# A change to a kernel

A Trainium2 kernel in Tile. Each change is traced through the code before it is run; then its result is given, and at the end why.

## The inputs

From the reference program:

~~~python
D_MODEL = 1024
BATCH = 1
SEQ = 512
DEPTH = 2
N_MIXERS = 2
N_HGRN_LAYERS = (DEPTH + 1) // 2
N_ATTN_LAYERS = DEPTH // 2
HGRN_EXPAND = 128
HGRN_HEADS = D_MODEL // HGRN_EXPAND
HGRN_KEY_DIM = HGRN_EXPAND
HGRN_VAL_DIM = D_MODEL // HGRN_HEADS
HGRN_QK_WIDTH = HGRN_HEADS * HGRN_KEY_DIM
HGRN_V_WIDTH = HGRN_HEADS * HGRN_VAL_DIM
HGRN_IN_WIDTH = 2 * HGRN_QK_WIDTH + 2 * HGRN_V_WIDTH
HGRN_CHUNK = 64
ATTN_HEAD_DIM = 128
DILATED_GROUPS = ((128, 1), (512, 4), (2048, 16))
HEADS_PER_GROUP = 4
N_GROUPS = len(DILATED_GROUPS)
ATTN_HEADS = HEADS_PER_GROUP * N_GROUPS
ATTN_WIDTH = ATTN_HEADS * ATTN_HEAD_DIM
ROPE_THETA = 10000.0
D_FF = ((8 * D_MODEL // 3 + 255) // 256) * 256
NORM_EPS = 1e-6
DEPTH_2 = 1
NSA_HEADS = 8
NSA_KV_GROUPS = 2
NSA_HPG = NSA_HEADS // NSA_KV_GROUPS
NSA_HEAD_DIM = 64
N_NSA_BRANCH = 3
CMP_LEN = 32
CMP_STRIDE = 16
CMP_HIDDEN = 128
SLC_LEN = 64
SLC_TOPK = 16
WINDOW = 512
Q_BLOCK = 128
FORCE_SCORE = 1.0e4
GLA_HEADS = 4
GLA_DK = 64
def setup_inputs(seed=0):
    out = dict(first_inputs(seed))
    for name, value in second_inputs(seed + 1).items():
        if name != "x":
            out[name + "_2"] = value
    return out
def setup_inputs(seed=0):
    import zlib
    import numpy as np
    out = dict(_drawn_inputs(seed))
    spreads = {}
    factors = {'hgrn_out_norm': 3.049,
     'norm_mix_2': 3.783,
     'cmp_pe_k_2': 8.0,
     'cmp_pe_v_2': 22.821,
     'gla_gate_b_2': 3.461,
     'gla_norm_2': 7.57,
     'norm_ffn_2': 12.243}
    for name, (base, spread) in spreads.items():
        noise = np.random.default_rng([zlib.crc32(name.encode()), seed]).standard_normal(out[name].shape)
        drawn = base * np.exp(spread * noise) if base else spread * noise
        out[name] = jnp.asarray(drawn.astype(out[name].dtype))
    for name, factor in factors.items():
        out[name] = (out[name] * factor).astype(out[name].dtype)
    return out
~~~

## The kernel

This version passes the check below. Parts that the changes do not touch are left out, as marked.

~~~python
from collections import deque
import numpy as np
import concourse.bass as bass
import concourse.tile as tile
from concourse import mybir
F32 = mybir.dt.float32
F32R = mybir.dt.float32r
U8 = mybir.dt.uint8
AF = mybir.ActivationFunctionType
ALU = mybir.AluOpType
AX = mybir.AxisListType
S = 512
D = 1024
KD = 8
FF = 22
FH = 11
NEG = -1e30
EPS = 1e-6
UNIT = 1024
VC = {}
_n = 0
for _name, _w in [
# ... lines 23 to 27 left out
NVEC = _n
CC = {}
_n = 0
for _name, _w in [
    ("ident", 128), ("lvl", 384), ("causal", 512), ("prev", 128), ("dil", 128), ("cadd", 128), ("cmul", 128), ("rsel", 4),
]:
    CC[_name] = (_n, _n + _w)
    _n += _w
NCONST = _n
GLA_O = 512 + 768 + 24
def nsa_rows():
    return np.concatenate([np.arange((e * 4 + j) * 64, (e * 4 + j) * 64 + 64) for j in range(4) for e in range(2)])
def weight_plan():
    plan = []
    def fm(name, ks, tiles, lead=1):
        out = []
        groups = [tiles[:lead]] + [[t] for t in tiles[lead:]]
        for grp in groups:
            for k in ks:
                for t in grp:
                    out.append((name, k, t))
        return out
    def cols(o, n=128):
        return np.arange(o, o + n)
    def ffn(name_in, name_down, name_up=None):
        out = []
        for half in range(2):
            tiles = []
            for i in range(FH):
                tiles.append(cols((half * FH + i) * 128))
                tiles.append(cols(FF * 128 + (half * FH + i) * 128))
            out += fm(name_in, range(KD), tiles, 2 if half == 0 else 1)
            out += fm(name_down, range(half * FH, half * FH + FH), [cols(m * 128) for m in range(8)], 2)
        return out
# ... lines 62 to 67 left out
    c += fm("hout", range(KD), [cols(m * 128) for m in range(8)], 4)
    plan.append(("hgrn", c))
    plan.append(("ffn0", ffn("fin0", "fdn0")))
    c = []
    for t in range(4):
        tiles = [cols(w * 1536 + (g * 4 + t) * 128) for g in range(3) for w in range(3)]
        c += fm("qkv", range(KD), tiles, 2 if t == 0 else 1)
    c += fm("aout", [4 * g + t for t in range(4) for g in (1, 2, 0)], [cols(m * 128) for m in range(8)], 4)
    plan.append(("attn", c))
    plan.append(("ffn1", ffn("fin1", "fdn1")))
    c = []
    o_kv = 512
# ... lines 80 to 87 left out
    tiles = [cols(o_kv), cols(o_kv + 128)]
# ... lines 89 to 94 left out
    tiles = [cols(o_kv + 256), cols(o_kv + 512)]
# ... lines 96 to 102 left out
    c += fm("wout2", range(KD), [cols(m * 128) for m in range(8)], 2)
    plan.append(("blk2", c))
    plan.append(("ffn2", ffn("fin2", "fdn2")))
    return plan
def plan_units(sec, chunks):
    units, cur, w = [], [], 0
    for i, ch in enumerate(chunks):
        n = len(ch[2])
        if w + n > UNIT or (sec == "hgrn" and w and i <= KD):
            units.append((cur, w))
            cur, w = [], 0
        cur.append(ch)
        w += n
    if cur:
        units.append((cur, w))
    return units
def key(x):
    t = getattr(x, "tensor", None)
    return (x[:].tensor if t is None else t).name
def is_ap(x):
    return hasattr(x, "rearrange")
class Clock:
    HOP = 0.4
    def __init__(self):
        self.free = {"pe": 0.0, "v": 0.0, "a": 0.0, "g": 0.0}
        self.written, self.read = {}, {}
    def ready(self, tiles):
        return max([0.0] + [self.written.get(key(t), (0.0, ""))[0] + self.HOP for t in tiles])
    def cost(self, eng, op, out, ins):
        n = 1
        for d in out.shape[1:]:
            n *= d
        if eng == "pe":
            if op == "transpose":
                return 0.107
            if ins[0].dtype == F32:
                return 2 * max(0.08, n * 0.000834)
            return n * 0.000417 if n >= 256 else max(0.08, n * 0.000834)
        if eng == "a":
            return 0.14 + n * 0.00083 if n > 16 else 0.1
# ... lines 143 to 147 left out
    def issue(self, eng, op, outs, ins):
        t = self.free[eng]
        def after(log, x):
            at, who = log.get(key(x), (0.0, eng))
            return at if who == eng else at + self.HOP
        for x in ins:
            t = max(t, after(self.written, x))
        for x in outs:
            t = max(t, after(self.written, x), after(self.read, x))
        t += self.cost(eng, op, outs[0], ins)
        self.free[eng] = t
# ... lines 159 to 161 left out
class Timed:
    def __init__(self, eng, name, clock):
        self.eng, self.name, self.clock = eng, name, clock
    def __getattr__(self, op):
        f = getattr(self.eng, op)
        def call(*args, **kw):
            r = f(*args, **kw)
            outs = [x for x in (kw.get("out"), kw.get("accum_out")) if x is not None]
            ins = [x for n, x in kw.items() if n not in ("out", "accum_out") and is_ap(x)]
            aps = [x for x in args if is_ap(x)]
            if kw.get("out") is None:
                outs.insert(0, aps.pop(0))
            self.clock.issue(self.name, op, outs, aps + ins)
            return r
        return call
class Weights:
    RAW, SPLIT = 3, 3
    def __init__(self, prog, ctx, aps):
        tc = prog.tc
        self.nc, self.v, self.a = tc.nc, prog.v, prog.a
        self.raw_p = ctx.enter_context(tc.tile_pool(name="w_raw", bufs=self.RAW))
        self.sp_p = ctx.enter_context(tc.tile_pool(name="w_split", bufs=self.SPLIT))
        self.units = []
        for sec, chunks in weight_plan():
            off = 0
            for cur, w in plan_units(sec, chunks):
                ap = aps[sec][off:off + 128 * w].rearrange("(p n) -> p n", p=128)
                self.units.append((ap, [len(c[2]) for c in cur], w))
                off += 128 * w
        self.n_dma = self.n_split = 0
        self.raw, self.split = {}, {}
        self.at, self.pos, self.idx = 0, 0, 0
        self.look = 1
    def ahead(self, i):
        while self.n_split < min(i + self.look, len(self.units)):
            u = self.n_split
            self.load(u + 1)
            w = self.units[u][2]
            raw = self.raw.pop(u)
            hi = self.sp_p.tile([128, UNIT], F32R, name="w_hi", tag="w_hi")
            lo = self.sp_p.tile([128, UNIT], F32R, name="w_lo", tag="w_lo")
            self.a.copy(hi[:, :w], raw[:, :w])
            self.v.tensor_sub(lo[:, :w], raw[:, :w], hi[:, :w].bitcast(F32))
            self.split[u] = (hi, lo)
            self.n_split += 1
        self.load(self.n_split + self.RAW - 1)
    def load(self, n):
        while self.n_dma < min(n, len(self.units)):
            u = self.n_dma
            ap, _, w = self.units[u]
            raw = self.raw_p.tile([128, UNIT], F32, name="w_raw", tag="w_raw")
            self.nc.sync.dma_start(raw[:, :w], ap)
            self.raw[u] = raw
            self.n_dma += 1
    def take(self, n):
        ap, widths, w = self.units[self.at]
        if self.idx == 0:
            self.split.pop(self.at - 1, None)
            self.ahead(self.at)
        assert widths[self.idx] == n, (self.at, self.idx, widths, n)
        hi, lo = self.split[self.at]
        r = hi[:, self.pos:self.pos + n], lo[:, self.pos:self.pos + n]
        self.idx += 1
        self.pos += n
        if self.idx == len(widths):
            self.at, self.idx, self.pos = self.at + 1, 0, 0
        return r
class Program:
    def __init__(self, tc, ctx, I, O, dbg=None):
        self.tc, self.nc, self.I, self.O = tc, tc.nc, I, O
# ... lines 232 to 236 left out
        PS = bass.MemoryType.PSUM
        self.const = ctx.enter_context(tc.tile_pool(name="const", bufs=1))
        self.p2 = ctx.enter_context(tc.tile_pool(name="p2", bufs=27))
        self.p4 = ctx.enter_context(tc.tile_pool(name="p4", bufs=26))
        self.small = ctx.enter_context(tc.tile_pool(name="small", bufs=24))
        self.ps_p = ctx.enter_context(tc.tile_pool(name="ps", bufs=8, space=PS))
        self.bg, self.hooks, self.evq = [], deque(), []
        self.after_norm = None
    def s2(self, name, shape=(128, 512), dt=F32):
        return self.p2.tile(list(shape), dt, name=name, tag="s2")
    def s4(self, name, shape=(128, 2, 512), dt=F32):
        return self.p4.tile(list(shape), dt, name=name, tag="s4")
    def pair(self, name):
        t = self.s4(name, dt=F32R)
        return t[:, 0], t[:, 1]
    def sm(self, name, shape=(128, 4)):
        return self.small.tile(list(shape), F32, name=name, tag="sm")
    def ps(self, shape=(128, 512)):
        return self.ps_p.tile(list(shape), F32, name="ps", tag="ps")
    def dbg(self, name, ap):
        if name in self.dbg_aps:
            self.nc.gpsimd.dma_start(self.dbg_aps[name], ap)
    def spawn(self, gen, needs=(), first=False):
        ent = [gen, self.clock.ready(needs)]
        self.bg.insert(0, ent) if first else self.bg.append(ent)
    def step(self, ent):
        try:
            ent[1] = self.clock.ready(next(ent[0]))
        except StopIteration:
            self.bg.remove(ent)
    def tick(self):
        now = self.clock.free["pe"]
        for ent in self.bg:
            if ent[1] <= now:
                return self.step(ent)
    def force(self):
        self.step(min(self.bg, key=lambda e: e[1]))
    def drain(self):
        while self.bg:
            self.force()
    def tile_end(self, evacs):
        self.evq += evacs
        if self.hooks:
            self.hooks.popleft()()
        if not self.hooks:
            for e in self.evq:
                e()
            self.evq = []
    def mm3(self, out, a, b, first, last):
        self.t.matmul(out, a[1], b[0], start=first, stop=False, skip_group_check=True)
        self.t.matmul(out, a[0], b[0], start=False, stop=False, skip_group_check=True)
        self.t.matmul(out, a[0], b[1], start=False, stop=last, skip_group_check=True)
    def mm(self, out, a, b, first=True, last=True):
        self.t.matmul(out, a, b, start=first, stop=last, skip_group_check=True)
    def tr(self, out, a):
        self.t.transpose(out, a, self.ident)
    def gemm(self, xs, M, evac, lead=1, ms=None):
        K = len(xs)
# ... lines 295 to 305 left out
    def norm_begin(self, gain, pre=None, operands=True):
        self.n_gain, self.n_pre, self.n_ops, self.n_last = gain, pre, operands, None
        self.u = [None] * KD
        self.n_acc = [None, None]
    def norm_feed(self, k):
        x = self.x[k]
        if not self.n_ops and k == KD - 1:
            self.n_last = self.s2("sq")
            self.a.activation(self.n_last, x, AF.Square)
            self.a.activation(x, x, AF.Copy, scale=self.n_gain[:, k:k + 1])
            return
        if self.n_ops:
            gn = self.n_gain[:, k:k + 1]
            hi, lo = self.pair("u")
            self.a.activation(hi, x, AF.Copy, scale=gn)
            self.v.scalar_tensor_tensor(lo, x, gn, hi.bitcast(F32), op0=ALU.mult, op1=ALU.subtract)
            self.u[k] = (hi, lo)
        scales = [1.0] if self.n_pre is None else [1.0, self.n_pre[:, k:k + 1]]
        for i, sc in enumerate(scales):
            if self.n_acc[i] is None:
                self.n_acc[i] = self.s2("sq_acc")
                self.a.activation(self.n_acc[i], x, AF.Square, scale=sc)
            else:
                sq = self.s2("sq")
                self.a.activation(sq, x, AF.Square, scale=sc)
                e = self.v if k == KD - 1 else self.g
                e.tensor_add(self.n_acc[i], self.n_acc[i], sq)
        if not self.n_ops:
            self.a.activation(x, x, AF.Copy, scale=self.n_gain[:, k:k + 1])
    def norm_stats(self):
        ps = self.ps()
# ... lines 337 to 344 left out
        if self.n_acc[1] is not None:
            r1 = self.r_tok
            sq = self.sm("r1sq")
            self.v.tensor_mul(sq, r1, r1)
            self.v.tensor_mul(sq, ps[:, 4:8], sq)
            r2 = self.rsqrt_small(sq)
            self.r1_tok = r1
            self.r_tok = self.sm("r12")
            self.v.tensor_mul(self.r_tok, r1, r2)
        self.n_acc = [None, None]
    def rsqrt_small(self, src):
        rt, r = self.sm("rt"), self.sm("r")
        self.a.activation(rt, src, AF.Sqrt, scale=1.0 / D, bias=self.eps)
        self.v.reciprocal(r, rt)
        return r
    def bcast(self, col, ps=None):
        ps = self.ps() if ps is None else ps
        for b in range(4):
            self.tr(ps[:, 128 * b:128 * b + 128], col[:, b:b + 1].to_broadcast([128, 128]))
        return ps
    def norm_bc(self):
        self.r_bc = self.s2("r_bc")
        self.v.tensor_copy(self.r_bc, self.bcast(self.r_tok))
        if self.after_norm:
            self.after_norm()
            self.after_norm = None
    def split(self, src, name):
        hi, lo = self.pair(name)
        self.a.copy(hi, src)
        self.v.tensor_sub(lo, src, hi.bitcast(F32))
        return hi, lo
    def load_x(self):
        self.x = []
        for k in range(KD):
            x = self.s2("x")
            self.nc.scalar.dma_start(x, self.I["xt"][k])
            self.x.append(x)
    def setup(self):
        nc, I = self.nc, self.I
        self.vec = self.const.tile([128, NVEC], F32, name="vec")
        nc.sync.dma_start(self.vec, I["vecs"])
        self.x = []
        for k in range(KD):
            self.x.append(self.s2("x"))
            nc.sync.dma_start(self.x[k], I["xt"][k])
            if k < self.W.RAW:
                self.W.load(k + 1)
        self.cst = self.const.tile([128, NCONST], F32, name="cst")
        self.ones = self.const.tile([128, 128], F32, name="ones")
        nc.vector.memset(self.ones, 1.0)
        self.eps = self.const.tile([128, 1], F32, name="eps")
# ... lines 396 to 399 left out
        self.lvl = self.const.tile([128, 384], U8, name="lvl")
        self.win_mask = self.cst[:, CC["causal"][0] + 384:CC["prev"][1]]
        self.V = {n: self.vec[:, a:b] for n, (a, b) in VC.items()}
    def decay(self, Q, K, T, Vj, done):
        v, a, g = self.v, self.a, self.g
        nk = K.shape[1]
        Sd = self.s4("Sd", (128, 2, 4, 128))
        S1, S2 = self.s2("S1", (128, 2, 2, 128)), self.s4("S2", (128, 2, 2, 256))
        heads = [(slice(i, i + 1), i) for i in range(2)] if nk == 2 else [(slice(0, 2), 0)]
        def sides(X, h):
            return X.rearrange("p a (n two h) -> p a n two h", two=2, h=h)
        ps = [self.ps((128, 2, 2, 128)) for _ in range(2)]
# ... lines 412 to 422 left out
        for li, h in enumerate((1, 2, 4, 8, 16, 32, 64)):
# ... lines 424 to 439 left out
            if h == 64:
                a.copy(Sd[0:64, :, :, 64:128], ps[0:64])
            else:
                dst = Sd.rearrange("p a c (n two h) -> p (a c) n two h", two=2, h=h)[:, :, :, 1, :]
# ... lines 444 to 447 left out
            T = Tn
            yield Q, K
        ps = self.ps((128, 2, 2, 128))
# ... lines 451 to 455 left out
        v.tensor_mul(K[:, :, 0:128], K[:, :, 0:128], Tv[:, :, 0, 1:2].to_broadcast([128, nk, 128]))
        a.copy(S1, ps)
        yield Q, K
        for j in range(2):
            ps = self.ps((128, 2, 256))
            for es, i in heads:
                self.mm(ps[:, es], K[:, i, 128 * j:128 * j + 128], Q[:, es, 256:512])
            a.copy(S2[:, :, j], ps)
        yield Sd, S1, S2
        o, st, rn = [], self.sm("hst", (128, 8)), self.sm("hrn", (128, 8))
        sq = self.s2("o_sq", (128, 4, 128))
        for e in range(2):
            o.append(self.decay_pv([Vj(e, j) for j in range(4)], Sd[:, e], S1[:, e], S2[:, e]))
            for i in range(4):
                a.activation(sq[:, i], o[e][:, i], AF.Square, accum_out=st[:, 4 * e + i:4 * e + i + 1])
            if e == 0:
                yield []
        a.activation(rn, st, AF.Sqrt, scale=1.0 / 128, bias=self.eps)
        yield [rn]
        v.reciprocal(rn, rn)
# ... lines 476 to 485 left out
    def decay_pv(self, V, Sd, S1, S2):
        ps = self.ps((128, 4, 128))
        for i in range(4):
            blocks = [(Sd[:, i], i)]
            if i % 2:
                blocks.append((S1[:, i // 2], i - 1))
            if i >= 2:
                blocks += [(S2[:, j, 128 * (i - 2):128 * (i - 1)], j) for j in range(2)]
            for n, (sb, j) in enumerate(blocks):
                self.mm(ps[:, i], sb, V[j], n == 0, n == len(blocks) - 1)
        return ps
    def hgrn(self):
        v, a, g = self.v, self.a, self.g
        lb, om = self.const.tile([128, 8], F32, name="lb"), self.const.tile([128, 8], F32, name="om")
        def lower_bounds():
            lg = self.V["lb"].rearrange("p (r k) -> p r k", r=3)
            mxl, ex = self.sm("lb_m", (128, 8)), self.const.tile([128, 3, 8], F32, name="lb_e")
            v.tensor_max(mxl, lg[:, 0], lg[:, 1])
            v.tensor_max(mxl, mxl, lg[:, 2])
            v.tensor_sub(ex, lg, mxl[:, None, :].to_broadcast([128, 3, 8]))
            a.activation(ex, ex, AF.Exp)
            v.tensor_add(lb, ex[:, 0], ex[:, 1])
            v.tensor_add(lb, lb, ex[:, 2])
            v.reciprocal(lb, lb)
            v.tensor_mul(lb, lb, ex[:, 0])
            v.tensor_scalar(om, lb, -1.0, 1.0, op0=ALU.mult, op1=ALU.add)
        self.norm_begin(self.V["mix0"])
        o = [None] * 8
        def done(h, ps):
            o[h] = self.s2("o_n")
            a.activation(o[h], ps, AF.Copy, scale=self.V["hg"])
        def swish(ps, name):
            t, sg = self.s2(name + "_t"), self.s2(name + "_s")
            v.tensor_mul(t, ps, self.r_bc)
            a.activation(sg, t, AF.Sigmoid)
            return t, sg
        for p in range(4):
            if p % 2 == 0:
                VT = [self.s4("V", (128, 2, 512)) for _ in range(2)]
# ... lines 525 to 538 left out
                def evac_v(VT=VT, banks=banks):
                    for b in range(4):
                        a.activation(VT[b // 2][:, b % 2], banks[b], AF.Copy, scale=self.r_tok[:, b:b + 1])
                if p == 0:
                    self.W.look = self.W.SPLIT
# ... lines 544 to 547 left out
            Q, K, F = self.s4("Q"), self.s4("K"), self.s4("F")
            def evac_qf(i, ps, Q=Q, K=K, F=F, p=p):
                e, h = i % 2, 2 * p + i % 2
                t, sg = swish(ps, "qf")
                if i < 2:
                    g.tensor_mul(Q[:, e], t, sg)
                else:
                    a.activation(F[:, e], sg, AF.Identity, scale=om[:, h:h + 1], bias=lb[:, h:h + 1])
                    a.activation(K[:, e], F[:, e], AF.Identity, scale=-1.0, bias=self.ones[:, 0:1])
            self.gemm(self.u, 4, evac_qf)
            self.spawn(self.decay(
# ... lines 559 to 562 left out
        def gate_head(h):
            v.tensor_mul(o[h], o[h], gs[h])
            og[h] = self.split(o[h], "og")
        def evac_g(h, ps):
            t, gs[h] = swish(ps, "g")
            g.tensor_mul(gs[h], t, gs[h])
            for i in range(h):
                if og[i] is None and o[i] is not None:
                    gate_head(i)
        def operand(h):
            while o[h] is None:
                self.force()
            if og[h] is None:
                gate_head(h)
            return og[h]
# ... lines 578 to 581 left out
    def residual_gemm(self, xs, gain_name, lead=2):
        self.norm_begin(self.V[gain_name])
        def evac(m, ps):
            self.v.tensor_add(self.x[m], self.x[m], ps)
            self.norm_feed(m)
        self.gemm(xs, 8, evac, lead=lead)
        self.hooks.extend([self.norm_stats, self.norm_bc])
    def attn(self):
# ... lines 590 to 596 left out
        def tables():
            v.tensor_mul(cosr, cosr, self.r_bc)
            v.tensor_mul(sinr, sinr, self.r_bc)
        self.after_norm = tables
        scale = 128.0 ** -0.5
        o = {}
        def scores(gi, q, k, st):
            w = 256 if gi == 0 else 128
            nb = 2 if gi == 0 else 1
            P = self.s4("P", (128, 4, w)) if gi == 0 else self.s2("P", (128, 4, w))
            m, l, nm = self.sm("m"), self.sm("l"), self.sm("nm")
            if gi:
                q, k = (z.rearrange("p (i r) -> p r i", r=4) for z in (q, k))
            else:
                q, k = (z.rearrange("p (b i) -> p b i", b=4) for z in (q, k))
            causal = self.c["causal"][:, 384:512]
            msk = self.c["dil"] if gi == 2 else causal
            ps = [self.ps((128, 4 // nb, w)) for _ in range(nb)]
            pv = [ps[b * nb // 4][:, b % (4 // nb)] for b in range(4)]
# ... lines 616 to 619 left out
            for b in range(4):
                n = w if b or gi else 128
                mk = self.win_mask[:, 0:n] if gi == 0 else msk
                v.tensor_tensor_reduce(out=P[:, b, 0:n], in0=pv[b][:, 0:n], in1=mk, op0=ALU.add, op1=ALU.max, scale=1.0, scalar=-3e38, accum_out=m[:, b:b + 1])
            v.tensor_scalar(nm, m, -scale, None, op0=ALU.mult)
            for b in range(4):
                n = w if b or gi else 128
                a.activation(P[:, b, 0:n], P[:, b, 0:n], AF.Exp, bias=nm[:, b:b + 1], scale=scale, accum_out=l[:, b:b + 1])
            st[gi] = (P, nm, l)
            yield []
        def values(gi, vT, st):
            ps = self.ps((128, 4, 128))
            vv = vT.rearrange("p (i r) -> p r i", r=4) if gi else vT.rearrange("p (b i) -> p b i", b=4)
            for b in range(4):
                self.tr(ps[:, b], vv[:, b])
            V = self.s4("V", (128, 4, 128))
            a.copy(V, ps)
            st["v", gi] = V
            yield []
        def merge(hg, st):
            L = self.sm("L", (128, 3, 4))
            lse0 = self.sm("lse0")
            for gi in range(3):
                P, nm, l = st[gi]
                dst = lse0 if gi == 0 else L[:, gi]
                a.activation(dst, l, AF.Ln)
                v.tensor_sub(dst, dst, nm)
            X = self.sm("X", (128, 4, 4))
            v.tensor_mul(X, lse0[:, :, None].to_broadcast([128, 4, 4]), self.c["rsel"][:, None, :].to_broadcast([128, 4, 4]))
# ... lines 649 to 652 left out
            v.tensor_copy(L[:, 0], ps[:, 0:4])
            mxl, sl = self.sm("mxl"), self.sm("sl")
            v.tensor_max(mxl, L[:, 0], L[:, 1])
            v.tensor_max(mxl, mxl, L[:, 2])
            v.tensor_sub(L, L, mxl[:, None, :].to_broadcast([128, 3, 4]))
            a.activation(L, L, AF.Exp)
            v.tensor_add(sl, L[:, 0], L[:, 1])
            v.tensor_add(sl, sl, L[:, 2])
            v.reciprocal(sl, sl)
            v.tensor_mul(L, L, sl[:, None, :].to_broadcast([128, 3, 4]))
            rl = [self.sm("rl") for _ in range(3)]
            for gi in range(3):
                v.reciprocal(rl[gi], st[gi][2])
# ... lines 666 to 670 left out
            for b in range(4):
                self.mm(ps[:, 4 * b:4 * b + 4], perm[1][:, b], L[:, 0])
            Y, c0 = self.sm("Y", (128, 4, 4)), self.sm("c0")
            v.tensor_mul(Y, ps[:, 0:16].rearrange("p (b r) -> p b r", r=4), self.c["rsel"][:, None, :].to_broadcast([128, 4, 4]))
            v.tensor_reduce(c0, Y, axis=AX.X, op=ALU.add)
            v.tensor_mul(rl[0], rl[0], c0)
            for b in range(4):
                n = 256 if b else 128
                v.tensor_scalar(st[0][0][:, b, 0:n], st[0][0][:, b, 0:n], rl[0][:, b:b + 1], None, op0=ALU.mult)
            yield [st[1][0]]
            oh = self.s4("o_hg")
            for gi in (1, 2, 0):
                P, V = st[gi][0], st["v", gi]
                PT = []
                for half in range(2 if gi == 0 else 1):
                    ps = self.ps((128, 4, 128))
                    b0 = half
                    for b in range(b0, 4):
                        self.tr(ps[:, b], P[:, b, 128 * half:128 * half + 128])
                    pt = self.s2("PT", (128, 4, 128))
                    (a.copy if half else v.tensor_copy)(pt[:, b0:4], ps[:, b0:4])
                    PT.append(pt)
                yield PT
                ps = self.ps((128, 4, 128))
                for b in range(4):
                    self.mm(ps[:, b], V[:, b], PT[0][:, b], b == 0, True)
                    if gi == 0 and b:
                        self.mm(ps[:, b], V[:, b - 1], PT[1][:, b], False, True)
                ot = oh[:, gi] if gi < 2 else self.s2("o_t")
                if gi:
                    a.copy(ot.rearrange("p (i r) -> p r i", r=4), ps)
                else:
                    a.copy(ot, ps.rearrange("p b i -> p (b i)"))
                o[hg, gi] = ot
                yield [st[2 if gi == 1 else 0][0]]
        def wait_merge(hg, st):
            while len(st) < 6:
                yield []
            yield [st[2][0]]
            yield from merge(hg, st)
        for hg in range(4):
            st, qk = {}, {}
            def evac(i, ps, st=st, qk=qk):
                gi, w = divmod(i, 3)
                if w == 2:
                    vT = self.s2("vT")
                    v.tensor_mul(vT, ps, self.r_bc)
                    self.spawn(values(gi, vT, st), [vT])
                    return
                t1, t2 = self.s2("t1"), self.s2("t2")
# ... lines 721 to 730 left out
        def operand(hg, gi):
            while (hg, gi) not in o:
                self.force()
            return self.split(o.pop((hg, gi)), "ao")
        order = [(hg, gi) for hg in range(4) for gi in (1, 2, 0)]
        self.residual_gemm([lambda i=i: operand(*i) for i in order], "ffn1", lead=4)
    def block2(self):
        v, a, g, t = self.v, self.a, self.g, self.t
        nc, I = self.nc, self.I
        ident = self.ident
        g1 = self.V["final"]
        def residual():
            ps = self.bcast(self.r1_tok)
            for k in range(KD):
                v.scalar_tensor_tensor(self.x[k], self.x[k], g1[:, k:k + 1], ps, op0=ALU.mult, op1=ALU.mult)
                if k % 2:
                    yield [self.x[k]]
# ... lines 748 to 754 left out
        gw2 = self.const.tile([16, 256], F32, name="gw2")
        nc.gpsimd.dma_start(gw2, I["gw2"])
        w1 = []
        for i in range(2):
            w1.append([self.s4("w1", (128, 8, 128)) for _ in range(2)])
            for h in range(2):
                nc.gpsimd.dma_start(w1[i][h], I["w1"][i, :, 8 * h:8 * h + 8])
        self.after_norm = lambda: self.spawn(residual(), [self.r_bc])
        kc, vc = self.const.tile([128, 2, 32], F32, name="kc"), self.const.tile([64, 128], F32, name="vc")
# ... lines 764 to 788 left out
        GK, GF = self.s4("GK"), self.s4("GF")
        GQ = [self.s4("GQ") for _ in range(2)]
# ... lines 791 to 793 left out
        def evac_1(i, ps):
            r = self.r_bc
            if i < 2:
                st = self.s4("st", (128, 2, 512))
                n = 496
                v.tensor_mul(st[0:64, 0, 0:n], ps[0:64, 0:n], r[0:64, 0:n])
# ... lines 800 to 805 left out
            else:
                for e in range(2):
                    sl = slice(64 * e, 64 * e + 64)
                    v.scalar_tensor_tensor(GQ[i // 2 - 1][sl, e], ps[sl], 0.125, r[sl], op0=ALU.mult, op1=ALU.mult)
        self.gemm(self.u, 6, evac_1, lead=2)
        VS = self.s4("VS", (128, 4, 256))
        VV = [self.s4("VV", (128, 2, 4, 128), dt=F32R) for _ in range(2)]
        GL = self.const.tile([128, 4, 40], F32, name="GL")
        VG = [self.s4("VG", (128, 2, 512)) for _ in range(2)]
        for half in range(2):
# ... lines 816 to 826 left out
            for b in range(4):
                r = self.r_tok[:, b:b + 1]
                vg = VG[b // 2][:, b % 2]
                if half == 0:
                    a.activation(VS[:, b], banks[b][:, 0:256], AF.Copy, scale=r)
                    a.activation(GL[:, b], banks[b][:, 256:296], AF.Copy, scale=r)
                    a.activation(vg[:, 0:108], banks[b][:, 296:404], AF.Copy, scale=r)
                else:
                    a.activation(vg[:, 108:512], banks[b][:, 0:404], AF.Copy, scale=r)
        for br in range(2):
            src = VS[:, :, 128 * br:128 * br + 128].rearrange("p b (e d) -> p e b d", e=2)
            a.copy(VV[br][:, :, :, 0:64], src)
            v.tensor_sub(VV[br][:, :, :, 64:128], src, VV[br][:, :, :, 0:64].bitcast(F32))
        gates = self.const.tile([128, 4, 24], F32, name="gates")
        go, rs, obf = [None] * 4, [None] * 4, [None] * 4
        def gla_done(h, ps):
            go[h] = self.s2("go")
            a.activation(go[h], ps, AF.Copy, scale=self.V["gn"])
            gla_gate(h)
        def gla_gate(h):
            if go[h] is not None and rs[h] is not None:
                obf[h] = rs[h]
                g.tensor_mul(obf[h], go[h], rs[h])
        def gla():
# ... lines 851 to 857 left out
            for j in range(2):
                ps = self.ps()
                self.mm(ps, gw2[:, 128 * j:128 * j + 128], lrT)
                z, e = self.s2("z"), self.s2("e")
                v.tensor_scalar(z, ps, self.V["gb"][:, j:j + 1], None, op0=ALU.add)
                v.scalar_tensor_tensor(e, z, -1.0, z, op0=ALU.mult, op1=ALU.max)
                a.activation(e, e, AF.Exp, scale=-1.0)
                a.activation(e, e, AF.Ln, bias=self.ones[:, 0:1])
                v.tensor_scalar(z, z, 0.0, None, op0=ALU.min)
                g.tensor_sub(z, z, e)
                a.activation(GF[:, j], z, AF.Exp, scale=1.0 / 16)
            for j in range(2):
                self.spawn(self.decay(
                    GQ[j], GK[:, j:j + 1], GF[:, j:j + 1],
                    lambda e, i, j=j: VG[i // 2][:, i % 2, 256 * j + 128 * e:256 * j + 128 * e + 128],
                    lambda e, ps, j=j: gla_done(2 * j + e, ps),
                ), [GQ[j], GK])
        self.spawn(gla(), [GL])
        KS, QS, qraw = [None] * 2, [None] * 4, [None] * 4
        oa = [None] * 4
        oan = [None] * 4
        def rope(raw, i):
            ps = self.ps()
            self.mm(ps, perm, raw)
            o, t2 = self.s2("rot"), self.s2("rot2")
            v.tensor_mul(t2, ps, tab[1])
            g.tensor_mul(o, raw, tab[0])
            g.tensor_add(o, o, t2)
            yield [o]
            parts = [slice(0, 64), slice(64, 128)]
            st = [self.s4("ks", dt=F32R) for _ in range(2)] if i < 2 else self.s4("qs", dt=F32R)
            for e in range(2):
                sl, ot = parts[e], parts[1 - e]
                if i < 2:
                    a.copy(st[e][sl, 0], o[sl])
                    a.copy(st[e][ot, 0], o[sl])
                else:
                    a.copy(st[sl, e], o[sl])
            yield st if i < 2 else [st]
            for e in range(2):
                sl, ot = parts[e], parts[1 - e]
                if i < 2:
                    hi = st[e][sl, 0].bitcast(F32)
                    v.tensor_sub(st[e][sl, 1], o[sl], hi)
                    v.tensor_sub(st[e][ot, 1], o[sl], hi)
                else:
                    v.tensor_sub(st[ot, e], o[sl], st[sl, e].bitcast(F32))
            if i < 2:
                KS[i] = st
            else:
                QS[i - 2] = st
        def gate(j, br):
            return gates.rearrange("p i (e j r) -> p i e j r", e=2, j=4)[:, :, :, j, br]
        def cmp_attn(j):
            q = qraw[j]
            ps = self.ps((128, 4, 2, 32))
            for i in range(4):
                self.mm(ps[:, i], q[:, 128 * i:128 * i + 128], kc)
            P = self.s2("Pc", (128, 4, 2, 32))
            m, l = self.sm("cm", (128, 4, 2)), self.sm("cl", (128, 4, 2))
            cadd, cmul = (self.c[n].rearrange("p (i n) -> p i n", n=32)[:, :, None, :].to_broadcast([128, 4, 2, 32]) for n in ("cadd", "cmul"))
            v.tensor_add(P, ps, cadd)
            v.tensor_reduce(m, P, axis=AX.X, op=ALU.max)
            v.tensor_sub(P, P, m[:, :, :, None].to_broadcast([128, 4, 2, 32]))
            a.activation(P, P, AF.Exp)
            yield [P]
            v.tensor_reduce(l, P, axis=AX.X, op=ALU.add)
            v.reciprocal(l, l)
            v.tensor_mul(l, l, gate(j, 0))
            g.tensor_mul(P, P, cmul)
            v.tensor_mul(P, P, l[:, :, :, None].to_broadcast([128, 4, 2, 32]))
            yield [P]
            ps = self.ps((64, 4, 128))
            for i in range(4):
                self.tr(ps[:, i], P[:, i].rearrange("p e n -> p (e n)"))
            PT = self.s2("PcT", (64, 4, 128))
            v.tensor_copy(PT, ps)
            yield [PT]
            ps = self.ps()
            self.mm(ps, vc, PT.rearrange("p i q -> p (i q)"))
            oa[j] = self.s2("oa")
            a.copy(oa[j], ps)
            qraw[j] = None
            yield []
        causal = self.c["causal"]
        def sc_stage(j, e, br):
            q, k = QS[j][:, e], KS[br][e]
            m, l, nm = self.sm("m"), self.sm("l"), self.sm("nm")
            P, off = [], []
            for grp in ((3,), (2,), (1, 0)):
                ps = self.ps()
                p = self.s2("P")
                o = 0
                for i in grp:
                    n = 128 * (i + 1)
                    self.mm(ps[:, o:o + n], q[:, 128 * i:128 * i + 128], k[:, 0, 0:n], True, False)
                    self.mm(ps[:, o:o + n], q[:, 128 * i:128 * i + 128], k[:, 1, 0:n], False, True)
                    P.append((i, p[:, o:o + n], ps[:, o:o + n]))
                    o += n
            for i, p, ps in P:
                n = 128 * (i + 1)
                v.tensor_tensor_reduce(out=p, in0=ps, in1=causal[:, 512 - n:512], op0=ALU.add, op1=ALU.max, scale=1.0, scalar=-3e38, accum_out=m[:, i:i + 1])
            v.tensor_scalar(nm, m, -1.0, None, op0=ALU.mult)
            for i, p, ps in P:
                a.activation(p, p, AF.Exp, bias=nm[:, i:i + 1], accum_out=l[:, i:i + 1])
            return {i: p for i, p, _ in P}, l
        def w_stage(j, e, br, P, l):
            v.reciprocal(l, l)
            v.tensor_mul(l, l, gate(j, br + 1)[:, :, e])
            for i in P:
                v.tensor_scalar(P[i], P[i], l[:, i:i + 1], None, op0=ALU.mult)
        def pt_stage(P):
            out = []
            for grp in ((0,), (1,), (2, 3)):
                ps, pt = self.ps(), self.s4("PT", dt=F32R)
                o = 0
                for kb in grp:
                    o0 = o
                    for i in range(kb, 4):
                        self.tr(ps[:, o:o + 128], P[i][:, 128 * kb:128 * kb + 128])
                        o += 128
                    out.append((kb, pt[:, 0, o0:o], pt[:, 1, o0:o]))
                a.copy(pt[:, 0, 0:o], ps[:, 0:o])
                v.tensor_sub(pt[:, 1, 0:o], ps[:, 0:o], pt[:, 0, 0:o].bitcast(F32))
            return out
        bank = {}
        def pv_stage(j, e, br, PT):
            if br == 0:
                bank[j, e] = self.ps()
            ps = bank[j, e]
            for kb, hi, lo in PT:
                for n, x in enumerate((hi, lo)):
                    self.mm(ps[:, 128 * kb:512], VV[br][:, e, kb], x, br == 0 and kb == 0 and n == 0, br == 1 and kb == 3 and n == 1)
            if br == 1:
                if e == 0:
                    oan[j] = self.s2("nsum")
                tmp, sl = self.s2("pv", (64, 512)), slice(64 * e, 64 * e + 64)
                a.copy(tmp, ps[64:128])
                v.tensor_add(oan[j][sl], ps[0:64], tmp)
                if e == 1:
                    g.tensor_add(oan[j], oan[j], oa[j])
                    ready.append(j)
        ready = []
        def nsa():
            jobs = [(j, e, br) for j in range(4) for e in range(2) for br in range(2)]
            sc, pt = {}, {}
            for n in range(len(jobs) + 2):
                if n < len(jobs):
                    j, e, br = jobs[n]
                    while oa[j] is None or KS[br] is None or QS[j] is None:
                        yield []
                    yield QS[j], KS[br][e]
                    sc[n] = sc_stage(*jobs[n])
                if 0 <= n - 1 < len(jobs):
                    yield sc[n - 1][0].values()
                    w_stage(*jobs[n - 1], *sc[n - 1])
                if 0 <= n - 2 < len(jobs):
                    yield [x for _, _, x in pt[n - 2]]
                    pv_stage(*jobs[n - 2], pt.pop(n - 2))
                if 0 <= n - 1 < len(jobs):
                    yield sc[n - 1][0].values()
                    pt[n - 1] = pt_stage(sc.pop(n - 1)[0])
                yield []
        mg = [None] * 8
        def evac_2(i, ps):
            r = self.r_bc
            if i < 2:
                raw = self.s2("kraw")
                v.tensor_mul(raw, ps, r)
                self.spawn(rope(raw, i), [raw])
            elif i < 6:
                j = i - 2
                qraw[j] = self.s2("qraw")
                v.scalar_tensor_tensor(qraw[j], ps, 0.125, r, op0=ALU.mult, op1=ALU.mult)
                self.spawn(rope(qraw[j], i), [qraw[j]])
                self.spawn(cmp_attn(j), [qraw[j], kc])
            elif i < 10:
                h = i - 6
                t1, sg = self.s2("rs"), self.s2("rsg")
                v.tensor_mul(t1, ps, r)
                a.activation(sg, t1, AF.Sigmoid)
                g.tensor_mul(t1, t1, sg)
                rs[h] = t1
                gla_gate(h)
                if h == 0:
                    self.spawn(nsa())
            else:
                m, s = divmod(i - 10, 2)
                if s == 0:
                    mg[m] = self.s4("mg")
                v.tensor_mul(mg[m][:, s], ps, r)
        self.gemm(self.u, 26, evac_2)
        self.u = None
        def ob(h):
            while obf[h] is None:
                self.force()
            return self.split(obf[h], "ob")
        def oa_t(j):
            while j not in ready:
                self.force()
            return self.split(oan[j], "oan")
        xg, xn = [lambda h=h: ob(h) for h in range(4)], [lambda j=j: oa_t(j) for j in range(4)]
        merged = []
        accs = {}
        def merge(m):
            pn, pg = accs[m]
            a.activation(mg[m], mg[m], AF.Sigmoid)
            v.tensor_mul(mg[m][:, 0], pn, mg[m][:, 0])
            v.tensor_mul(mg[m][:, 1], pg, mg[m][:, 1])
            g.tensor_add(mg[m][:, 0], mg[m][:, 0], mg[m][:, 1])
            merged.append(self.split(mg[m][:, 0], "mr"))
        for m in range(0, 8, 2):
            ng, nn = [], []
            self.gemm(xg, 2, lambda _, ps: ng.append(ps), lead=2)
            self.gemm(xn, 2, lambda _, ps: nn.append(ps), lead=2 if m == 0 else 1)
            for i in range(2):
                accs[m + i] = nn[i], ng[i]
                merge(m + i)
        self.residual_gemm(merged, "ffn2")
    def ffn(self, gain_name, pre=None, gain=None, operands=True):
        v, a, g = self.v, self.a, self.g
        for half in range(2):
            hh = [None] * FH
            sr = {}
            def evac_up(i, ps):
                if i % 2 == 0:
                    gs, sg = self.s2("gs"), self.s2("sg")
                    v.tensor_mul(gs, ps, self.r_bc)
                    a.activation(sg, gs, AF.Silu)
                    g.tensor_mul(sg, sg, self.r_bc)
                    sr[i // 2] = sg
                else:
                    h = self.s2("h")
                    v.tensor_mul(h, ps, sr.pop(i // 2))
                    hh[i // 2] = self.split(h, "h")
            self.gemm(self.u, 2 * FH, evac_up, lead=2 if half == 0 else 1)
            if half == 1:
                self.norm_begin(self.V[gain_name] if gain_name else gain, pre=pre, operands=operands)
            def evac_dn(m, ps):
                if half == 1 and m == KD - 1:
                    a.activation(self.sm("warm", (128, 1)), self.eps, AF.Sqrt)
                v.tensor_add(self.x[m], self.x[m], ps)
                if half == 1:
                    self.norm_feed(m)
            self.gemm(hh, 8, evac_dn, lead=2)
        self.hooks.extend([self.norm_stats, self.norm_bc])
    def finish(self):
        self.hooks.clear()
        self.norm_stats()
        ps = self.bcast(self.r_tok)
        r = self.s2("r_bc")
        self.a.copy(r, ps)
        for k in (0, 1, 2, 3, 7, 4, 5, 6):
            if k % 4 == 3:
                self.g.tensor_mul(self.x[k], self.x[k], r)
            else:
                self.v.tensor_mul(self.x[k], self.x[k], ps)
            self.nc.sync.dma_start(self.O["out"][k], self.x[k])
    def run(self, ctx, stop=None):
# ... lines 1117 to 1128 left out
        g12 = self.const.tile([128, 8], F32, name="g12")
# ... lines 1130 to 1138 left out
    def dump(self):
        while self.hooks:
            self.hooks.popleft()()
        for k in range(KD):
            self.nc.sync.dma_start(self.O["out"][k], self.x[k])
def consts():
    c = np.zeros((128, NCONST), np.float32)
    def put(n, v):
        a, b = CC[n]
        c[:, a:b] = v.reshape(128, b - a)
# ... lines 1149 to 1154 left out
    put("lvl", lvl)
    put("causal", np.where(np.arange(512)[None] <= 384 + p[:, None], 0, NEG).astype(np.float32))
    put("prev", np.where(p[None] >= p[:, None], 0, NEG).astype(np.float32))
    put("dil", np.where((p[None] <= p[:, None]) & ((p[:, None] - p[None]) % 4 == 0), 0, NEG).astype(np.float32))
# ... lines 1159 to 1165 left out
def rope_tables():
    inv = 1.0 / (np.float32(10000.0) ** (np.arange(0, 128, 2, dtype=np.float32) / np.float32(128)))
    ang = (np.arange(S, dtype=np.float32)[None] * inv.astype(np.float32)[:, None]).astype(np.float32)
    c, s = np.cos(ang.astype(np.float64)), np.sin(ang.astype(np.float64))
    return np.stack([np.concatenate([c, c]), np.concatenate([s, -s])]).astype(np.float32)
def rope2_tables():
    inv = np.float32(500000.0) ** (-np.arange(8, dtype=np.float32) / np.float32(8))
    ang = (np.arange(S, dtype=np.float32)[None] * inv.astype(np.float32)[:, None]).astype(np.float64)
    c, s = np.ones((2, 64, S)), np.zeros((2, 64, S))
    c[:, 0:8] = c[:, 8:16] = np.cos(ang)
    s[:, 0:8], s[:, 8:16] = -np.sin(ang), np.sin(ang)
    sw = np.zeros((128, 128), np.float32)
    for e in (0, 64):
        for d in range(8):
            sw[e + d + 8, e + d] = sw[e + d, e + d + 8] = 1.0
    return np.stack([c.reshape(128, S), s.reshape(128, S)]).astype(np.float32), sw
def perms():
    p = np.arange(128)
    a = np.stack([(p[None] == 32 * b + p[:, None] // 4) for b in range(4)], axis=1).astype(np.float32)
    return np.stack([a, a.transpose(2, 1, 0)])
def feat(a):
    return np.asarray(a, np.float32).reshape(-1, 128).T
def host_arrays(inp):
# ... lines 1189 to 1197 left out
    for sec, chunks in weight_plan():
        parts = []
        for cur, w in plan_units(sec, chunks):
            parts.append(np.concatenate([mats[n][128 * k:128 * k + 128][:, c] for n, k, c in cur], axis=1).ravel())
        arrays[sec] = np.concatenate(parts)
    lg = f["hgrn_lb_logits"].reshape(3, 8, 128).transpose(2, 0, 1).reshape(128, 24)
# ... lines 1204 to 1213 left out
    for n in ("cmp_k_w2_2", "cmp_v_w2_2"):
        small.append(np.concatenate([f[n][0], f[n][0]], axis=1))
    for n in ("cmp_pe_k_2", "cmp_pe_v_2"):
        small.append(f[n][0].reshape(2, 16, 64).transpose(0, 2, 1).reshape(128, 16))
    small.append(np.zeros((128, 96), np.float32))
    arrays["small"] = np.concatenate(small, axis=1)
    arrays["w1"] = np.stack([f[n][0].reshape(2, 16, 64, 128).transpose(0, 2, 1, 3).reshape(128, 16, 128) for n in ("cmp_k_w1_2", "cmp_v_w1_2")])
    arrays["gw2"] = f["gla_gate_w2_2"][0]
    return arrays
def kernel(**inputs):
# ... lines 1224 to 1228 left out
    I = {n[3:]: nc.dram_tensor(n, a.shape, mybir.dt.from_np(a.dtype), kind="ExternalInput").ap() for n, a in arrays.items()}
    O = {"out": nc.dram_tensor("out", (KD, 128, S), F32, kind="ExternalOutput").ap()}
# ... lines 1231 to 1236 left out
~~~

## The check

Each version is built for the chip and then run in the instruction-level simulator with its race detector on. The run must end, and the outputs must be finite and agree with the reference within bounds. A version can fail by a data race, a semaphore race, a deadlock, NaN or inf, wrong values, a read of memory that it has not written, or a refusal by the build. The simulator fills memory that was never written with NaN and refuses most reads of bytes that still belong to an earlier tile. Tile gives a tile its slot at its first write; tiles of one tag take their slots in the order in which the code first writes them, while other ready work may be reordered; a deadlock over slots is found when the kernel is built.

## Change 1, to the kernel above

~~~diff
--- before.py
+++ after.py
@@ -942,8 +942,8 @@
         causal = self.c["causal"]
         def sc_stage(j, e, br):
             q, k = QS[j][:, e], KS[br][e]
-            m, l, nm = self.sm("m"), self.sm("l"), self.sm("nm")
-            P, off = [], []
+            l, nm = self.sm("l"), self.sm("nm")
+            P = {}
             for grp in ((3,), (2,), (1, 0)):
                 ps = self.ps()
                 p = self.s2("P")
@@ -952,34 +952,35 @@
                     n = 128 * (i + 1)
                     self.mm(ps[:, o:o + n], q[:, 128 * i:128 * i + 128], k[:, 0, 0:n], True, False)
                     self.mm(ps[:, o:o + n], q[:, 128 * i:128 * i + 128], k[:, 1, 0:n], False, True)
-                    P.append((i, p[:, o:o + n], ps[:, o:o + n]))
+                    P[i] = p[:, o:o + n]
+                    v.tensor_tensor_reduce(
+                        out=P[i], in0=ps[:, o:o + n], in1=causal[:, 512 - n:512], op0=ALU.add, op1=ALU.min,
+                        scale=-1.0, scalar=3e38, accum_out=nm[:, i:i + 1])
+                    a.activation(P[i], P[i], AF.Exp, bias=nm[:, i:i + 1], scale=-1.0, accum_out=l[:, i:i + 1])
                     o += n
-            for i, p, ps in P:
-                n = 128 * (i + 1)
-                v.tensor_tensor_reduce(out=p, in0=ps, in1=causal[:, 512 - n:512], op0=ALU.add, op1=ALU.max, scale=1.0, scalar=-3e38, accum_out=m[:, i:i + 1])
-            v.tensor_scalar(nm, m, -1.0, None, op0=ALU.mult)
-            for i, p, ps in P:
-                a.activation(p, p, AF.Exp, bias=nm[:, i:i + 1], accum_out=l[:, i:i + 1])
-            return {i: p for i, p, _ in P}, l
+            return P, l
         def w_stage(j, e, br, P, l):
             v.reciprocal(l, l)
             v.tensor_mul(l, l, gate(j, br + 1)[:, :, e])
             for i in P:
                 v.tensor_scalar(P[i], P[i], l[:, i:i + 1], None, op0=ALU.mult)
         def pt_stage(P):
-            out = []
+            out, rest = [], []
             for grp in ((0,), (1,), (2, 3)):
-                ps, pt = self.ps(), self.s4("PT", dt=F32R)
+                ps, (hi, lo) = self.ps(), self.pair("PT")
                 o = 0
                 for kb in grp:
                     o0 = o
                     for i in range(kb, 4):
                         self.tr(ps[:, o:o + 128], P[i][:, 128 * kb:128 * kb + 128])
                         o += 128
-                    out.append((kb, pt[:, 0, o0:o], pt[:, 1, o0:o]))
-                a.copy(pt[:, 0, 0:o], ps[:, 0:o])
-                v.tensor_sub(pt[:, 1, 0:o], ps[:, 0:o], pt[:, 0, 0:o].bitcast(F32))
-            return out
+                    out.append((kb, hi[:, o0:o], lo[:, o0:o]))
+                a.copy(hi[:, 0:o], ps[:, 0:o])
+                rest.append((lo[:, 0:o], ps[:, 0:o], hi[:, 0:o]))
+            return out, rest
+        def rest_stage(rest):
+            for lo, ps, hi in rest:
+                v.tensor_sub(lo, ps, hi.bitcast(F32))
         bank = {}
         def pv_stage(j, e, br, PT):
             if br == 0:
@@ -1001,7 +1002,7 @@
         def nsa():
             jobs = [(j, e, br) for j in range(4) for e in range(2) for br in range(2)]
             sc, pt = {}, {}
-            for n in range(len(jobs) + 2):
+            for n in range(len(jobs) + 3):
                 if n < len(jobs):
                     j, e, br = jobs[n]
                     while oa[j] is None or KS[br] is None or QS[j] is None:
@@ -1009,15 +1010,15 @@
                     yield QS[j], KS[br][e]
                     sc[n] = sc_stage(*jobs[n])
                 if 0 <= n - 1 < len(jobs):
-                    yield sc[n - 1][0].values()
                     w_stage(*jobs[n - 1], *sc[n - 1])
                 if 0 <= n - 2 < len(jobs):
-                    yield [x for _, _, x in pt[n - 2]]
-                    pv_stage(*jobs[n - 2], pt.pop(n - 2))
-                if 0 <= n - 1 < len(jobs):
-                    yield sc[n - 1][0].values()
-                    pt[n - 1] = pt_stage(sc.pop(n - 1)[0])
-                yield []
+                    yield sc[n - 2][0].values()
+                    pt[n - 2], rest = pt_stage(sc.pop(n - 2)[0])
+                    yield [x for _, x, _ in pt[n - 2]]
+                    rest_stage(rest)
+                if 0 <= n - 3 < len(jobs):
+                    yield [x for _, _, x in pt[n - 3]]
+                    pv_stage(*jobs[n - 3], pt.pop(n - 3))
         mg = [None] * 8
         def evac_2(i, ps):
             r = self.r_bc
~~~

### Trace

1. The diff, hunk by hunk.
   - `sc_stage`: the `m` tile (tag `sm`) and the `v.tensor_scalar(nm, m, -scale...)` step go. `tensor_tensor_reduce` now uses `op1=ALU.min, scale=-1.0, scalar=3e38` and writes `nm[:, i:i + 1]` directly. The Exp takes `scale=-1.0`. Both run inside the score loop, straight after each block's two matmuls. `P` becomes a dict.
   - `pt_stage`: uses `self.pair("PT")`, copies `hi`, and returns the low-part subtractions as `rest`.
   - `rest_stage`: new; performs the subtractions later, so three `ps` tiles live across a yield.
   - `nsa`: the loop runs to `len(jobs) + 3`. `w_stage` follows `sc_stage` without a yield, `pt_stage` moves from n-1 to n-2, `pv_stage` from n-2 to n-3.

2. Is the softmax still right in sign? Before: out = s + mask, m = max, nm = -m, exp(out + nm). After, with the scale applied to the result of op0: out = -(s + mask), and the min seeded with 3e38 gives -max(s + mask), which is the old `nm`. Then Exp of `-1.0 * out + nm` is exp(s + mask - max). A masked entry is about +1e30 in `out`, below 3e38, and each row has its unmasked diagonal, so the min is finite; exp(-1e30) gives 0. The Trainium skill states func(scale * in + bias) for ScalarE, which fits. No printed call used a scale other than 1.0 in this reduction; if the scale were applied to `in0` alone, the mask sign would be wrong. The Trainium skill does not say which; the operand's place beside op0 and op1 suggests the scaled result. This is a small remaining doubt.

3. Are the columns of `nm` and `l` written before they are read? The groups are (3,), (2,), (1, 0); each i writes `nm[:, i]` and then reads it in its own Exp, and writes `l[:, i]` by accumulation. All four columns of `l` exist before `v.reciprocal(l, l)`. The removed `m` has no remaining reader. Closed.

4. Group (1, 0) shares one bank: i=1 takes columns 0:256, i=0 takes 256:384. VectorE now reads 0:256 between the PE writes for i=1 and i=0. Could they collide? The Trainium skill warns that a PE write and a VectorE read of one bank and quadrant at once raise an error. Tile tracks dependencies per PSUM bank and serializes two engines within one tensor, so the i=0 matmul waits for the read. Its `start=True` clears bits, not data, and i=1 has already finished both accumulating matmuls. No conflict.

5. `pt_stage` layout. `pair` gives `t[:, 0]`, `t[:, 1]` of an F32R (128, 2, 512) tile, the same shape as before. Group (0,) fills 512 columns, (1,) fills 384, (2, 3) fills 256 + 128. `rest` holds `lo[:, 0:o]`, `ps[:, 0:o]`, `hi[:, 0:o]`, with o at the group's final value. Who writes `lo` before `pv_stage` reads it? `rest_stage(rest)` runs in iteration n for job n-2; `pv_stage` reads that job in iteration n+1. The slices cover the columns exactly.

6. Loop trips with 16 jobs: n runs 0..18.
   - n=0: `sc[0]` only. n=1: `sc[1]`, w(0).
   - n=2: `sc[2]`, w(1), `pt_stage` on job 0, whose `w_stage` ran at n=1; rest(0).
   - n=3: `sc[3]`, w(2), pt(1), rest(1), pv(0).
   - n=16: w(15), pt(14), pv(13). n=17: pt(15), rest(15), pv(14). n=18: pv(15).

   `sc.pop` happens only after the last `w_stage` for that job. pv(0) and pv(1) are still consecutive br 0 and br 1 of one `(j, e)`, so `bank[j, e]` opens before it is used and the start flag falls on kb=0, which covers all 512 columns. The final pv appends `ready` as before, so `oa_t` ends.

7. Does the longer life of P tiles deadlock tag `s2` (27 slots)? At sc(n), jobs n, n-1 and n-2 can be live: 9 tiles against 6 earlier. Late in the phase: x 8, r_bc 1, oa/oan about 4 plus one partial, rs/obf 4, P 9 give about 27, with unseen tables uncounted. If sc(n)'s last P must wait, what frees a slot? Likely the transposes of P(n-2), whose `w_stage` is already issued and which themselves need no later `s2` tile. They need `ps` tiles ordered after sc(n)'s three; those three can be first written by matmuls alone, though the i=0 matmul still waits for the VectorE read of i=1. With 8 banks: sc at most 3, one open `bank`, pt 3, one for the GEMM. The sums are tight, but likely there is no cycle.

8. Tag `s4` (26): PT tiles of two jobs now overlap, 6 against 3. With KS 4, QS 4, VV 2, mg 8 and ob 4, the worst simultaneous case reaches 28. PT(n-2) then waits for PT(n-3), released by pv(n-3). That needs PT(n-3), VV and at most one `ps` bank, and no further `s4` tile. The pt transposes ahead of it in the `ps` order need no `s4` slot. The wait resolves.

9. Three `ps` tiles now stay live over `yield [x for _, x, _ in pt[n - 2]]`, during which the GEMM or other generators may take banks. Their releasing `tensor_sub` needs only `ps`, `hi` and a `lo` in an already allocated tile. It needs no later tile itself, so a full pool likely waits and does not lock. The unseen `gemm` leaves the exact bank count open.

10. Tag `sm` loses one tile per job, so pressure falls. The yielded items are APs, which `key` accepts. Removing yields removes only emission points, not dependencies; Tile still orders w(n-1) after its Exp by access. `self.a.copy` and `tensor_sub` keep operands that are legal for ScalarE and VectorE reading PSUM.

11. Weighing: no certain fault was met. The riskiest new accesses are the deferred `tensor_sub` on PSUM held across a yield, closed by `rest_stage(rest)` ahead of the next iteration's pv, and the negated reduction, closed by `scale=-1.0` in both the reduce and the Exp. Slot pressure in `s2` and `s4` is the main residual risk. The forecast is a pass.

Verdict before the run: it passes the check (chance of passing: 77 in 100).

### Result

The version passed the check.

## Why change 1 passed

A near version deadlocked:

~~~text
DeadlockException: Deadlock detected!
Tile PTl_11281 (needed by I-11309, InstTensorTensor from kernel.py::168) is waiting for a slot of tag 's2' of pool 'p2' (bufs=27); all of that tag's slots are held by PTh_11272, PTh_11280, PTh_11287, PTl_11273, P_11196, P_11202, P_11208, P_11240, P_11246, P_11252, oa_11101, oa_11141, oa_11185, oa_11228, r_bc_9780, rs_10889, rs_10975, rs_11019, rs_11078, x_2059, x_2061, x_2063, x_2065, x_2067, x_2069, x_2071, x_2073.
[cut]
~~~

From that version to this one:

~~~diff
--- before.py
+++ after.py
@@ -968,5 +968,5 @@
             out, rest = [], []
             for grp in ((0,), (1,), (2, 3)):
-                ps, hi, lo = self.ps(), self.s2("PTh", dt=F32R), self.s2("PTl", dt=F32R)
+                ps, (hi, lo) = self.ps(), self.pair("PT")
                 o = 0
                 for kb in grp:
~~~

The weakest place is the low half that `pt_stage` now postpones to `rest_stage`. A tile takes its slot at its first write, a rule of the Tile facts given.

In the near version, `self.s2("PTl", dt=F32R)` is first written by `v.tensor_sub(lo, ps, hi.bitcast(F32))`, after the three `PTh` copies. Its message shows this: an InstTensorTensor needs `PTl_11281` while 3 `PTh`, 1 `PTl`, 6 `P`, 4 `oa`, 1 `r_bc`, 4 `rs` and 8 `x` hold all 27 slots. The `PT` holders go only after `pv_stage`, emitted later behind the next `sc_stage`; the older `P` tiles go only after their own, later `pt_stage`. The rest of the cycle, probably through the `ps` banks that the waiting subtractions hold, is likely; the message is cut.

In this version `ps, (hi, lo) = self.ps(), self.pair("PT")` makes both halves one `s4` tile. `a.copy(hi[:, 0:o], ps[:, 0:o])` gives it its slot, so the later subtraction asks for none and does not hold its bank for want of one. Dropping the four `PT` holders also leaves 23 in `s2`, and three more `P` tiles make 26. The simulator pass covers the sign change in the reduction.

On a chip. No chip run of this version is shown, and a pass in the simulator leaves that open.

The trace in hindsight. The forecast was right. Step 9 decided it: the subtraction needs "a `lo` in an already allocated tile", which is exactly where the near version failed.

Step 1 misquotes "`v.tensor_scalar(nm, m, -scale...)`": the line removed from `sc_stage` has `-1.0`. Step 8's "worst simultaneous case reaches 28" omits the 8 `u` pairs, held while `self.gemm(self.u, 26, evac_2)` runs; `u` 8, `mg` 8, `KS` 4, `QS` 4, `VV` 2 and `PT` 6 make 32 by the same static count.

Step 7's "one for the GEMM" is too low for the merge: both `ng` banks stay unread until `merge(m)` while the `xn` GEMM, with `lead=2` at `m == 0`, opens two more and its operand `oa_t` can still force `nsa`. Steps 7 and 9 rest on the left-out `gemm` for banks. The pass settles, in the simulator, the doubt on `scale=-1.0` in step 2 and, when the kernel is built, the slot and bank pressure of steps 7 to 9.

To carry over. When a change postpones an operation that makes a tile's first write, check whether that write needs a new slot while later-emitted work holds the old ones; a half of a tile already written needs none.
